# A change to a kernel

A Trainium2 kernel in Tile. Each change is traced through the code before it is run; then its result is given, and at the end why.

## The inputs

From the reference program:

~~~python
D_MODEL = 1024
BATCH = 1
SEQ = 512
DEPTH = 2
MIX_WIDTH = D_MODEL
HEAD_DIM = 64
N_HEADS_DIFF = MIX_WIDTH // (4 * HEAD_DIM)
N_HEADS_FOX = MIX_WIDTH // (2 * HEAD_DIM)
DIFF_WIDTH = N_HEADS_DIFF * 2 * HEAD_DIM
FOX_WIDTH = N_HEADS_FOX * HEAD_DIM
IN_WIDTH = 3 * DIFF_WIDTH + 3 * FOX_WIDTH + N_HEADS_FOX
ROT_DIM = HEAD_DIM // 4
ROPE_THETA = 500000.0
Q_BLOCK = 128
D_FF = ((8 * D_MODEL // 3 + 255) // 256) * 256
EPS = 1e-6
NEG_INF = -1e30
DEPTH_2 = 1
SB_HEADS = 8
SB_HEAD_DIM = 64
SB_WIDTH = SB_HEADS * SB_HEAD_DIM
HG_HEADS = 4
HG_KEY_DIM = 128
HG_VAL_DIM = 128
HG_KEY_WIDTH = HG_HEADS * HG_KEY_DIM
HG_WIDTH = HG_HEADS * HG_VAL_DIM
HG_CHUNK = 64
MIX_WIDTH_2 = SB_WIDTH + HG_WIDTH
FFN_HIDDEN = -(-8 * D_MODEL // (3 * 256)) * 256
IN_SIZES = (SB_WIDTH, SB_WIDTH, SB_WIDTH, HG_KEY_WIDTH, HG_KEY_WIDTH,
            HG_WIDTH, HG_WIDTH, D_MODEL, D_MODEL)
IN_WIDTH_2 = sum(IN_SIZES)
_drawn_inputs = setup_inputs
def setup_inputs(seed=0):
    out = dict(first_inputs(seed))
    for name, value in second_inputs(seed + 1).items():
        if name != "x":
            out[name + "_2"] = value
    return out
def setup_inputs(seed=0):
    import zlib
    import numpy as np
    out = dict(_drawn_inputs(seed))
    spreads = {}
    factors = {'norm1_g_2': 8.0,
     'q_norm_g_2': 26.425,
     'k_norm_g_2': 27.515,
     'lb_table_2': 8.0,
     'hg_norm_g_2': 8.0,
     'norm2_g_2': 7.617}
    for name, (base, spread) in spreads.items():
        noise = np.random.default_rng([zlib.crc32(name.encode()), seed]).standard_normal(out[name].shape)
        drawn = base * np.exp(spread * noise) if base else spread * noise
        out[name] = __import__('jax').numpy.asarray(drawn.astype(out[name].dtype))
    for name, factor in factors.items():
        out[name] = (out[name] * factor).astype(out[name].dtype)
    return out
~~~

## The kernel

This version passes the check below. Parts that the changes do not touch are left out, as marked.

~~~python
import math
from contextlib import ExitStack
import numpy as np
import concourse.bass as bass
import concourse.tile as tile
from concourse import mybir
from concourse._compat import with_exitstack
F32 = mybir.dt.float32
F32R = mybir.dt.float32r
BF16 = mybir.dt.bfloat16
I32 = mybir.dt.int32
U32 = mybir.dt.uint32
ALU = mybir.AluOpType
AF = mybir.ActivationFunctionType
AX = mybir.AxisListType
PSUM = bass.MemoryType.PSUM
P = 128
S = 512
NT = S // P
D = 1024
KD = D // P
HD = 64
DEPTH = 2
NDIFF = 4
NFOX = 8
# ... lines 26 to 29 left out
NEG = -1e30
ROT = 16
THETA = 500000.0
INPUTS = (
    "x", "positions", "attn_pre_g", "w_in", "forget_bias", "lam_q1", "lam_k1", "lam_q2", "lam_k2", "diff_sub_g",
    "w_out", "attn_post_g", "ffn_pre_g", "w_gate", "w_up", "w_down", "ffn_post_g", "norm1_g_2", "w_in_2",
    "q_norm_g_2", "k_norm_g_2", "lb_table_2", "hg_norm_g_2", "w_branch_2", "w_out_2", "norm2_g_2",
# ... lines 37 to 48 stand in the diff
        self.after, self.take, self.give = list(after), dict(take or {}), dict(give or {})
        self.ready = None
class Pipe:
    def __init__(self, caps, window=48):
        self.free = {k: [0.0] * n for k, n in caps.items()}
        self.main, self.fill, self.window = [], [], window
    def possible(self, op, t):
        for a in op.after:
            if a.ready is None:
                return None
            t = max(t, a.ready)
        for k, n in op.take.items():
            if len(self.free[k]) < n:
                return None
# ... lines 63 to 78 stand in the diff
            now += op.pe
            end = now
            if op.dve:
                dve = max(dve, now) + op.dve * SLACK
                end = dve
            if op.act:
                act = max(act, now) + op.act * SLACK
# ... lines 86 to 94 stand in the diff
    def __init__(self, ctx, tc, a, out, stop=None, dump=None):
        self.tc, self.nc, self.a, self.out = tc, tc.nc, a, out
        self.stop = stop
        self.dumps = dump
        e = lambda n, b, **k: ctx.enter_context(tc.tile_pool(name=n, bufs=b, **k))
        self.cp = e("const", 1)
        self.wp = e("w", 1)
        self.sp = e("slots", 1)
        self.small = e("small", 1)
        self.ps = e("ps", 1, space=PSUM)
        self.n = 0
    def nm(self, s):
        self.n += 1
        return f"{s}_{self.n}"
    def slot(self, name, dt=F32R):
        return self.sp.tile([P, 1024], dt, tag="S", name=self.nm(name), bufs=NSLOT)
# ... lines 111 to 117 stand in the diff
        return self.small.tile([P, w], F32, tag=name, name=self.nm(name), bufs=4)
    def bank(self, kind):
        bufs = {"g": 3, "l": 3, "t": 2}[kind]
        return self.ps.tile([P, 512], F32, tag=kind, name=self.nm("ps" + kind), bufs=bufs)
    def banks(self):
        return [self.bank("g" if t < 3 else "l") for t in range(NT)]
    def mm3(self, out, wh, wl, xh, xl, first, last):
        mm = self.nc.tensor.matmul
        mm(out, wh, xh, start=first, stop=False)
        mm(out, wh, xl, start=False, stop=False)
        mm(out, wl, xh, start=False, stop=last)
    def split(self, hi, lo, src, scale=None):
        nc = self.nc
        if scale is None:
            nc.scalar.activation(hi, src, AF.Copy)
            nc.vector.tensor_tensor(lo, src, _f(hi), op=ALU.subtract)
        else:
            nc.scalar.activation(hi, src, AF.Copy, scale=scale)
            nc.vector.scalar_tensor_tensor(lo, src, scale, _f(hi), op0=ALU.mult, op1=ALU.subtract)
    def wunit(self, src3):
        _, k, n = src3.shape
        raw = self.r1024("wr")[:, :k * n]
        self.nc.sync.dma_start(raw.rearrange("p (k n) -> p k n", k=k), src3)
        hi = self.wp.tile([P, 1024], F32R, tag="wh", name=self.nm("wh"), bufs=4)[:, :k * n]
        lo = self.wp.tile([P, 1024], F32R, tag="wl", name=self.nm("wl"), bufs=4)[:, :k * n]
        self.split(hi, lo, raw)
# ... lines 144 to 153 left out
    def rstd2(self, s0, s1, n):
        c = self.tiny("c", 1)
        self.nc.vector.tensor_scalar(c, s0, 1.0 / n, EPS, op0=ALU.mult, op1=ALU.add)
        u = self.tiny("u", 1)
        self.nc.vector.tensor_scalar(u, s1, 1.0 / n, c, op0=ALU.mult, op1=ALU.add)
        return self.pow_half(u, 1)
    def sumsq(self, src):
        ss = self.tiny("ss", 1)
        junk = self.sp.tile([P, 512], BF16, tag="junk", name=self.nm("junk"), bufs=1)
        self.nc.scalar.activation(junk, src, AF.Square, accum_out=ss)
        return ss
    def exp_ln_table(self, after=None):
        i = self.nc.scalar.preload_act_table_set("natural_log_exp_and_others")
        if after is not None:
            self.tc.add_manual_dep(i.ins, after.ins.name, mybir.DependencyInfo(
                mybir.DependencyClass.NoSync, mybir.DependencyReason.DATA), reason="activation table")
    def gain(self, src_row):
        g = self.sp.tile([P, 1024], F32, tag="gb", name=self.nm("gb"), bufs=2)
        self.nc.sync.dma_start(g, src_row.partition_broadcast(P))
        return g
    def constants(self):
        nc, a, cp = self.nc, self.a, self.cp
        c = lambda shape, dt, name: cp.tile(shape, dt, name=name)
        self.ident = c([P, P], F32, "ident")
        nc.sync.dma_start(self.ident, a["c_ident"])
        negm = self.f512("negm")[:, :2 * P].rearrange("p (m q) -> p m q", m=2)
# ... lines 180 to 187 stand in the diff
        nc.gpsimd.memset(self.mhalf, -0.5)
        self.one = c([P, 1], F32, "one")
        nc.vector.memset(self.one, 1.0)
    def rotary_tables(self):
        nc, a, cp = self.nc, self.a, self.cp
        pi_ = cp.tile([P, NT], I32, name="pos_i")
        nc.sync.dma_start(pi_, a["positions"].rearrange("o (t p) -> p (o t)", p=P))
        pf = cp.tile([P, NT], F32, name="pos_f")
        nc.vector.tensor_copy(pf, pi_)
        H = ROT // 2
        ang = cp.tile([P, NT, H], F32, name="ang")
# ... lines 199 to 207 left out
        tmp = self.f512("rot")
        used = [0]
        def t(n):
            used[0] += NT * H
            return tmp[:, used[0] - NT * H:used[0]]
# ... lines 213 to 238 left out
    def norm_to_T(self, x, g, hT, t):
        nc = self.nc
        r = self.rstd2(*[self.sumsq(x[h]) for h in range(2)], D)
        for half in range(2):
            xn = self.f512("xn")
            nc.vector.scalar_tensor_tensor(xn, x[half], r, g[:, half * 512:(half + 1) * 512], op0=ALU.mult, op1=ALU.mult)
            pt = self.bank("t")
# ... lines 246 to 251 left out
    def mm_T(self, ps, un, hT, ncol=P, tok=slice(0, S), ks=range(KD)):
# ... lines 253 to 256 left out
        ps = self.bank("g")
# ... lines 258 to 261 left out
    def proj_T_ops(self, w, c0, hT, then, **last):
        st = {}
        def mm(j):
            if j == 0:
                st["ps"] = self.bank("g")
            self.mm_T(st["ps"], st["un"], hT, ks=(2 * j, 2 * j + 1))
            if j == 3:
                then(st["ps"])
        ops = [self.load_op(st, "un", lambda: self.unit_T(w, c0, P))]
# ... lines 271 to 275 left out
    def proj_tok(self, w, c0, hT, evac, t_outer=False):
        for op in self.proj_tok_ops(w, c0, hT, evac, t_outer):
            op.fn()
    def proj_tok_ops(self, w, c0, hT, evac, t_outer=False, **last):
# ... lines 280 to 283 left out
        def mm(u, t):
            if t not in pss:
                pss[t] = self.bank("g" if t < 3 or t_outer else "l")
            un, ps = units[u], pss[t]
            for kk in range(2):
                k = 2 * u + kk
                mm_(ps, hT[0][:, k, tok(t)], un[0][:, kk, :], start=k == 0, stop=False)
                mm_(ps, hT[0][:, k, tok(t)], un[1][:, kk, :], start=False, stop=False)
                mm_(ps, hT[1][:, k, tok(t)], un[0][:, kk, :], start=False, stop=k == KD - 1)
            if u == 3:
                evac(t, ps)
        loads = [self.load_op(units, u, lambda u=u: self.wunit(src(u))) for u in range(4)]
        def op(u, t):
            o = Op(lambda: mm(u, t), pe=1.3, after=[loads[u]], **(last if u == 3 else {}))
            bank = "g" if t < 3 or t_outer else "l"
# ... lines 299 to 310 left out
    def out_tok_ops(self, w, chunks, first, finish, tail):
# ... lines 312 to 314 left out
        kept = [None] * NT
        pss = {}
        src = lambda u, half: w[u * 256:(u + 1) * 256, half * 512:(half + 1) * 512].rearrange("(k p) c -> p k c", p=P)
        def mm(ps, t, un, u):
            for kk in range(2):
                h, l = chunks[2 * u + kk]
                mm_(ps, h[:, tok(t)], un[0][:, kk, :], start=u == 0 and kk == 0, stop=False)
                mm_(ps, h[:, tok(t)], un[1][:, kk, :], start=False, stop=False)
                mm_(ps, l[:, tok(t)], un[0][:, kk, :], start=False, stop=u == nu - 1 and kk == 1)
# ... lines 324 to 333 left out
        order = [(0, u, t) for u in range(nu) for t in range(NT)] + [(1, u, t) for u in range(nu - tail) for t in range(NT)]
# ... lines 335 to 338 left out
        for half, u, t in order:
            while queue and queue[0] in list(loads)[:list(loads).index((half, u)) + 2]:
                steps.append(loads[queue.pop(0)])
            bank = "g" if t < 3 else "l"
# ... lines 343 to 372 left out
    def plain_add(self, dst, gnext=None, hT=None):
        nc = self.nc
        def half(t, ps, h):
            rows, cols = slice(t * P, (t + 1) * P), slice(h * 512, (h + 1) * 512)
# ... lines 377 to 381 left out
        def finish(t, x0, ps):
            x1 = half(t, ps, 1)
            if gnext is not None:
                self.norm_to_T([x0, x1], gnext, hT, t)
        return lambda t, ps: half(t, ps, 0), finish
    def ffn(self, wg, wu, wd, hT, first, finish):
# ... lines 388 to 390 left out
        def gated(f, pg, pu):
            nonlocal silu
            sg = self.f512("sg")
            silu = nc.scalar.activation(sg, pg, AF.Silu)
            nc.vector.tensor_tensor(sg, pu, sg, op=ALU.mult)
            s = self.slot("gT") if f < 18 else self.pT("gT")
            self.split(s[:, :512], s[:, 512:1024], sg)
            chunks.append((s[:, :512], s[:, 512:1024]))
        units = [self.unit_T(w, f * P, P) for f in range(2) for w in (wg, wu)]
        pss = [self.bank("g") for _ in units]
        for half in range(2):
            for ps, un in zip(pss, units):
                self.mm_T(ps, un, hT, tok=slice(half * 256, half * 256 + 256))
        for f in range(KF):
            if f < 2:
                gated(f, pss[2 * f], pss[2 * f + 1])
            else:
# ... lines 408 to 432 stand in the diff
        N = (i + 1) * P
        L = self.bank("l")
        mm = self.nc.tensor.matmul
# ... lines 436 to 444 stand in the diff
            for j in range(i + 1):
                o = self.pT_off(i) + j * P
                self.nc.tensor.matmul(O[:, i * width:(i + 1) * width], pt[:, o:o + P], v[j][:, cs], start=j == 0, stop=j == i)
        return O
    def head_norm(self, O, r0=None):
        nc = self.nc
        sq = self.f512("sq")
        nc.scalar.activation(sq, O, AF.Square)
        ss = self.tiny("ss4", 4)
        nc.vector.tensor_reduce(ss, sq.rearrange("p (i e) -> p i e", i=4), axis=AX.X, op=ALU.add)
        if r0 is not None:
            for _ in range(2):
                nc.vector.tensor_tensor(ss, ss, r0, op=ALU.mult)
        r = self.rstd(ss, P, 4)
        if r0 is not None:
            nc.vector.tensor_tensor(r, r, r0, op=ALU.mult)
        on = self.f512("on")
        self.rows_scaled(on.rearrange("p (i e) -> p i e", i=4), O.rearrange("p (i e) -> p i e", i=4), r)
# ... lines 463 to 485 stand in the diff
            self.nc.tensor.transpose(tp[:, i * P:(i + 1) * P], on[:, i * P:(i + 1) * P], self.ident)
        self.split(dst[:, :512], dst[:, 512:], tp, scale)
    def keep_tok(self, *args, **kw):
        kept, ops = self.keep_tok_ops(*args, **kw)
        for op in ops:
            op.fn()
        return kept
    def keep_tok_ops(self, w, c0, hT, name, fn=None, t_outer=False, **last):
        sl, kept = [], []
        def evac(t, ps):
            if t % 2 == 0:
                sl.append(self.slot(name, F32))
            kept.append(sl[t // 2][:, (t % 2) * 512:(t % 2 + 1) * 512])
            if fn is None:
                self.nc.scalar.activation(kept[t], ps, AF.Copy)
            else:
                fn(kept[t], ps)
        return kept, self.proj_tok_ops(w, c0, hT, evac, t_outer, **last)
    def first_layer(self, l, hT, out):
        nc, a = self.nc, self.a
        w = a["w_in"][l]
# ... lines 507 to 513 stand in the diff
            fb = self.small.tile([P, 1], F32, tag="fb", name=self.nm("fb"), bufs=2)[:NFOX]
            nc.sync.dma_start(fb, a["forget_bias"][l:l + 1, :].rearrange("o h -> h o"))
            z, e_, l_, c_ = (self.f512(x)[:NFOX] for x in ("fz", "fe", "fl", "fc"))
            nc.vector.tensor_scalar(z, pf[:NFOX], fb, None, op0=ALU.add)
            nc.vector.scalar_tensor_tensor(e_, z, -1.0, z, op0=ALU.mult, op1=ALU.min)
            nc.scalar.activation(e_, e_, AF.Exp)
            nc.scalar.activation(l_, e_, AF.Ln, bias=1.0)
            nc.vector.scalar_tensor_tensor(z, z, 0.0, l_, op0=ALU.min, op1=ALU.subtract)
            nc.vector.tensor_tensor_scan(c_, self.one[:NFOX].broadcast_to([NFOX, S]), z, 0.0, op0=ALU.mult, op1=ALU.add)
            cs, ncs = (self.pT(x)[:NFOX, :1024].rearrange("h (a n) -> h a n", a=2) for x in ("cs", "ncs"))
            self.split(cs[:, 0, :], cs[:, 1, :], c_)
            nc.scalar.activation(ncs, _f(cs), AF.Copy, scale=-1.0)
            for dst, src_ in ((Cq, cs), (Ck, ncs)):
                nc.sync.dma_start(dst.rearrange("a h n -> h a n"), _f(src_))
        lv, lt = [], self.f512("lv")
        for n in ("lam_q1", "lam_k1", "lam_q2", "lam_k2"):
            t_ = lt[:, len(lv) * HD:(len(lv) + 1) * HD]
            nc.sync.dma_start(t_, a[n][l].partition_broadcast(P))
            lv.append(t_)
        ls = self.tiny("ls", 4)
        for j in range(2):
            nc.vector.tensor_tensor(lv[2 * j], lv[2 * j], lv[2 * j + 1], op=ALU.mult)
            nc.vector.tensor_reduce(ls[:, j:j + 1], lv[2 * j], axis=AX.X, op=ALU.add)
        nc.scalar.activation(ls[:, 2:4], ls[:, 0:2], AF.Exp)
        lam = self.small.tile([P, 1], F32, tag="lam", name=self.nm("lam"), bufs=2)
        nc.vector.tensor_tensor(lam, ls[:, 2:3], ls[:, 3:4], op=ALU.subtract)
        nc.vector.tensor_scalar(lam, lam, -1.0, -lam_init, op0=ALU.mult, op1=ALU.add)
        gs = self.small.tile([P, 1], F32, tag="gs", name=self.nm("gs"), bufs=2)
        nc.sync.dma_start(gs, a["diff_sub_g"][l:l + 1, :].rearrange("o e -> e o"))
        nc.vector.tensor_scalar(gs, gs, 1.0 - lam_init, None, op0=ALU.mult)
        qk = [[], []]
        def rotary(t, ps, T, sc):
            if t == 0:
                T.extend(self.slot("dq") for _ in range(4))
# ... lines 548 to 555 stand in the diff
            nc.vector.tensor_tensor(q4, u, v_, op=ALU.add)
            return q
        def rotary_T(t, q, T):
            tp = self.bank("t")
            for c in range(4):
                nc.tensor.transpose(tp[:, c * P:(c + 1) * P], q[:, c * P:(c + 1) * P], self.ident)
            for c in range(4):
                self.split(T[c][:, tok(t)], T[c][:, 512 + t * P:512 + (t + 1) * P], tp[:, c * P:(c + 1) * P])
        def rotary_ops(side):
            c0, sc = ((0, HD ** -0.5), (512, 1.0))[side]
            qs = {}
            ops = self.proj_tok_ops(w, c0, hT, lambda t, ps: qs.__setitem__(t, rotary(t, ps, qk[side], sc)),
                                    act=0.6, dve=0.65, lat=LAT, give={})
            tail = ops[-4:]
            for t, o in enumerate(tail):
                o.take["f"] = 1
                if t == 0:
                    o.take["S"] = 4
            trs = [Op(lambda t=t: rotary_T(t, qs[t], qk[side]), pe=0.43, dve=0.8, act=0.8, lat=LAT, after=[tail[t]],
# ... lines 575 to 581 stand in the diff
                    rs.append(self.tiny("r4", 4))
                q, k = qk[0][h], qk[1][h]
                x = []
                for m in range(2):
                    rows = slice(m * HD, (m + 1) * HD)
                    L, N = self.logits(i, q[rows, :512], q[rows, 512:], k[rows, :512], k[rows, 512:], 0)
                    r = rs[0][:, i:i + 1] if m == 0 else self.tiny("r1", 1)
                    x.append((*self.softmax(L, N, r), r))
                (e0, s0, _), (e1, _, r1) = x
                c = self.tiny("lr", 1)
                nc.vector.tensor_scalar(c, r1, lam, s0, op0=ALU.mult, op1=ALU.mult)
                nc.vector.scalar_tensor_tensor(e0, e1, c, e0, op0=ALU.mult, op1=ALU.add)
                es[i] = e0, N
            def D(on):
                m = self.slot("mT")
# ... lines 597 to 607 stand in the diff
            return a, b, c, d
        fox = [None] * (NFOX // 2)
        def fox_qk(pr, side):
            c0, sc, C, r0 = ((1536 + pr * P, HD ** -0.5, Cq, HD), (2048 + pr * P, None, Ck, HD + 2))[side]
            return self.proj_T_ops(w, c0, hT, lambda ps: fox_split(pr, side, ps, sc, C, r0),
                                   act=1.2, dve=1.3, lat=3.0, take={"S": 2})
        def fox_split(pr, side, ps, sc, C, r0):
            hi = self.slot("fh").rearrange("p (a c) -> p a c", a=2)
            lo = self.slot("fl").rearrange("p (a c) -> p a c", a=2)
            nc.gpsimd.memset(_f(hi[HD:HD + 4]), 1.0)
            nc.sync.dma_start(_f(hi[r0:r0 + 2]), C[:, 2 * pr:2 * pr + 2, :])
            for b in range(2):
                self.split(hi[:HD, b, :], lo[:HD, b, :], ps[b * HD:(b + 1) * HD, :], sc)
# ... lines 621 to 651 stand in the diff
        rot = [rotary_ops(side) for side in range(2)]
        va, va_ops = self.keep_tok_ops(w, 1024, hT, "va", act=0.6, lat=LAT)
        va_ops[-4].take["S"] = va_ops[-2].take["S"] = 1
        fill += rot[0][0] + rot[1][0] + va_ops
        for pr in range(1, NFOX // 2):
            fill += fq[pr][0] + fq[pr][1]
        done = {}
        def add_fox(h):
# ... lines 660 to 667 stand in the diff
                x.after += rot[0][1] + rot[1][1]
            c.after += va_ops[-4:]
            if h == NDIFF - 1:
                c.give["S"] += 2
            done[h] = d
            pipe.main += self.stagger(a, b) + [c, d]
        for h in (0, 1):
            add_fox(h)
        pipe.main += rot[0][1] + rot[1][1]
        for h in range(NDIFF):
# ... lines 678 to 690 stand in the diff
    @staticmethod
    def stagger(a, b):
        return [a[0], a[1], b[0], a[2], b[1], a[3], b[2], b[3]]
    @staticmethod
    def lazy(make):
        box = []
        def get():
            if not box:
                box.append(make())
            return box[0]
        return get
    def first_block(self):
# ... lines 703 to 705 left out
        hT = self.new_hT()
        self.xs = x0
        for t in range(NT):
            self.norm_to_T(self.load_x(t), g, hT, t)
        self.rotary_tables()
        for l in range(DEPTH):
            gp, gn = self.gain(a["attn_post_g"][l]), self.gain(a["ffn_pre_g"][l])
            hT2 = self.new_hT()
            dst = self.xbuf[2 * l]
            self.first_layer(l, hT, lambda mT: self.out_tok_ops(a["w_out"][l], mT, *self.post_norm(gp, gn, hT2, dst), TAIL))
# ... lines 716 to 722 left out
            dst = self.xbuf[2 * l + 1]
# ... lines 724 to 733 left out
        nc.scalar.activation(e, e, AF.Exp, scale=-1.0)
        nc.scalar.activation(e, e, AF.Ln, bias=1.0)
        nc.vector.scalar_tensor_tensor(e, ps, 0.0, e, op0=ALU.min, op1=ALU.subtract)
# ... lines 737 to 774 left out
    def hg_ops(self, h, keys, after, iv, gg, finish):
        nc = self.nc
        mm = nc.tensor.matmul
# ... lines 778 to 784 left out
        def diagonal():
            t = self.pT("attn", F32)
            st["diag"], st["off"] = t[:, :S], t[:, S:]
            L = self.bank("l")
# ... lines 789 to 792 left out
        def scaled(m):
            kq, ps_ = st["kq"], st["ps"]
            X = self.f512("X")
# ... lines 796 to 808 left out
        def products(m):
            X, off = st.pop(m), st["off"]
            L = self.bank("l")
# ... lines 812 to 834 left out
        def out():
            where = {(0, 1): 0, (2, 3): 1, (0, 2): 2, (0, 3): 3, (1, 2): 4, (1, 3): 5}
            O = self.bank("t")
            for i in range(NT):
                for j in range(i + 1):
                    lhs = blk(st["diag"], i) if j == i else blk(st["off"], where[j, i])
                    mm(blk(O, i), lhs, iv[j][:, h * P:(h + 1) * P], start=j == 0, stop=j == i)
            on = self.head_norm(O)
            o4 = on.rearrange("p (i e) -> p i e", i=4)
            for t in range(NT):
                nc.gpsimd.tensor_tensor(o4[:, t, :], o4[:, t, :], gg[t][:, h * P:(h + 1) * P], op=ALU.mult)
            st["on"] = on
        ops = [Op(same, lat=1.5, after=after, take={"f": 1})]
        ops.append(Op(diagonal, pe=0.15, dve=0.6, after=ops, take={"l": 1, "pT": 1}, give={"l": 1, "f": 1}))
        s, ps = ops[0], []
        for m in (1 << b for b in range(9)):
            s = Op(lambda m=m: scaled(m), dve=0.7, act=0.7, lat=2.0, after=[s], take={"f": 1})
            pe = 0.43 if m < P else 0.45 if m == P else 0.9
            ps.append(Op(lambda m=m: products(m), pe=pe, dve=0.35 if m < P // 2 else 0, act=0 if m < P // 2 else 0.4, lat=0.5,
                         after=[s, ops[1]], take={"l": 1}, give={"l": 1, "f": 1}))
            ops += [s, ps[-1]]
        ps[-1].give["S"] = 2
        ops.append(Op(out, pe=2.2, dve=1.5, act=0.6, lat=LAT + 2.0, after=ps, take={"t": 1, "f": 2},
                      give={"t": 1, "pT": 1, "f": 1}))
        ops.append(Op(lambda: finish(st["on"]), pe=0.43, act=0.6, dve=0.7, lat=LAT, after=ops[-1:], take={"t": 1, "S": 1},
                      give={"t": 1, "f": 1}))
        return ops
    def stick(self, i, z, N):
# ... lines 863 to 865 left out
        nc.scalar.activation(l, l, AF.Exp, scale=-1.0)
        nc.scalar.activation(l, l, AF.Ln, bias=1.0)
        nc.vector.scalar_tensor_tensor(l, z[:, :N], 0.0, l, op0=ALU.max, op1=ALU.add)
        R = self.f512("sR", "e")[:, :N]
# ... lines 870 to 873 left out
    def second_block(self, hT):
# ... lines 875 to 894 left out
            return (self.proj_T_ops(w, 2048 + h * P, hT, key, act=3.3, dve=2.3, lat=LAT, take={"S": 2, "e": 2}, give={"e": 2})
                    + self.proj_T_ops(w, 1536 + h * P, hT, query, act=2.2, dve=1.2, lat=LAT, take={"e": 1}, give={"e": 1}))
# ... lines 897 to 902 left out
        vs, vs_ops = self.keep_tok_ops(w, 1024, hT, "vs", act=0.6, lat=LAT)
        for ops in gg_ops, vs_ops:
            for t in (0, 2):
                ops[t - 4].take["S"] = 1
        qk = [[], []]
        def norm_tok(t, ps, T):
            if t == 0:
                T.extend(self.slot("sq") for _ in range(4))
            q = self.f512("nq")
            nc.scalar.activation(q, ps, AF.Square)
            ss = self.tiny("ss8", 8)
            nc.vector.tensor_reduce(ss, q.rearrange("p (m c) -> p m c", m=8), axis=AX.X, op=ALU.add)
            self.rows_scaled(q.rearrange("p (m c) -> p m c", m=8), ps.rearrange("p (m c) -> p m c", m=8), self.rstd(ss, HD, 8))
            return q
        def norm_T(t, q, T, g):
            tp = self.bank("t")
            for c in range(4):
                nc.tensor.transpose(tp[:, c * P:(c + 1) * P], q[:, c * P:(c + 1) * P], self.ident)
            for c in range(4):
                self.split(T[c][:, tok(t)], T[c][:, 512 + t * P:512 + (t + 1) * P], tp[:, c * P:(c + 1) * P], g)
        def qk_ops(side):
            qs = {}
            ops = self.proj_tok_ops(w, side * 512, hT, lambda t, ps: qs.__setitem__(t, norm_tok(t, ps, qk[side])),
                                    act=0.6, dve=1.4, lat=LAT + 2, give={})
            tail = ops[-4:]
            for t, o in enumerate(tail):
                o.take["f"] = 1
                if t == 0:
                    o.take["S"] = 4
# ... lines 932 to 958 stand in the diff
            load = self.load_op(un, 0, lambda: self.wunit(wb[o:o + 512, c2 * 256:(c2 + 1) * 256].rearrange("(k p) c -> p k c", p=P)))
            def gated(cc, ps):
                sg[cc] = self.sigmoid(ps)
            def product(cc):
                ps = self.bank("g")
                cs = slice(cc * P, (cc + 1) * P)
                for k in range(4):
                    self.mm3(ps, un[0][0][:, k, cs], un[0][1][:, k, cs], src[k][:, :512], src[k][:, 512:], k == 0, k == 3)
                store(c2 * 2 + cc, ps, sg[cc])
            gates = []
            for cc in range(2):
                gates += self.proj_T_ops(w, c0 + (c2 * 2 + cc) * P, hT, lambda ps, cc=cc: gated(cc, ps), act=2.2, dve=0.6,
                                         lat=LAT, take={"e": 1})
            out = [Op(lambda cc=cc: product(cc), pe=2.56, after=[load, *after, gates[4], gates[9]], take={"g": 1}, give={"g": 1, "e": 1},
                      lat=LAT, **last) for cc in range(2)]
            return gates + [load], out
        zhg = []
        def keep(c, ps, sg):
            if c % 2 == 0:
                zhg.append(self.slot("zhg", F32))
            nc.vector.tensor_tensor(zhg[-1][:, (c % 2) * 512:(c % 2 + 1) * 512], ps, sg, op=ALU.mult)
        mixed = []
        def mix(c, ps, sg):
            nc.vector.tensor_tensor(sg, ps, sg, op=ALU.mult)
            nc.gpsimd.tensor_tensor(sg, sg, zhg[c // 2][:, (c % 2) * 512:(c % 2 + 1) * 512], op=ALU.add)
            m = self.slot("mx")
            self.split(m[:, :512], m[:, 512:], sg)
            mixed.append((m[:, :512], m[:, 512:]))
        pipe = Pipe({"g": 3, "l": 3, "t": 2, "S": NSLOT - 2, "e": 6, "f": 4, "pT": 4}, 200)
        gates = [gate_ops(h) for h in range(4)]
        hg = [self.hg_ops(h, lambda h=h: raw[h], gates[h], iv, gg, lambda on, h=h: hg_finish(h, on)) for h in range(4)]
        for x in hg:
            x[-2].after += gg_ops[-4:]
        hg[3][-2].give["S"] = 4
        q, k = qk_ops(0), qk_ops(1)
        for x in hg[:2] + [q[1]] + hg[2:] + [k[1]]:
            pipe.main += x
        stick = [stick_ops(h, q[1] + k[1]) for h in range(8)]
        for x in stick:
            pipe.main += x
        fill = gates[0] + gates[1] + gg_ops + gates[2] + gates[3] + q[0] + k[0] + vs_ops
        done = [x[-1] for x in hg]
        zb = [branch(c2, ohg, done, 4608, 512, keep, dve=0.6) for c2 in range(4)]
        for c2, (b, out) in enumerate(zb):
            out[0].take["S"] = 1
            fill += b + out
        zb[3][1][1].give["S"] = 4
        done = [x[-1] for x in stick if x]
        for c2 in range(4):
            b, out = branch(c2, osb, done, 3584, 0, mix, dve=1.2, act=0.6)
            for x in out:
# ... lines 1010 to 1016 stand in the diff
        self.out_tok(a["w_out_2"][0], mixed, *self.plain_add(dst, gn, hT2), TAIL)
        self.xs = dst
        self.ffn(a["w_ffn_gate_2"][0], a["w_ffn_up_2"][0], a["w_ffn_down_2"][0], hT2, *self.plain_add(self.out))
@with_exitstack
def body(ctx: ExitStack, tc: tile.TileContext, a: dict, out, stop=None):
    kn = Kern(ctx, tc, a, out, stop)
    dram = ctx.enter_context(tc.tile_pool(name="dram", bufs=1, space=bass.MemoryType.DRAM))
    kn.xbuf = [dram.tile([S, D], F32, name=f"xres{i}") for i in range(5)]
    kn.cbuf = [dram.tile([2, NFOX, S], F32, name=f"cbuf{i}") for i in range(4)]
    kn.constants()
    hT = kn.first_block()
    if hT is None:
        for t in range(NT):
# ... lines 1030 to 1058 left out
~~~

## The check

Each version is built for the chip and then run in the instruction-level simulator with its race detector on. The run must end, and the outputs must be finite and agree with the reference within bounds. A version can fail by a data race, a semaphore race, a deadlock, NaN or inf, wrong values, a read of memory that it has not written, or a refusal by the build. The simulator fills memory that was never written with NaN and refuses most reads of bytes that still belong to an earlier tile. Tile gives a tile its slot at its first write; tiles of one tag take their slots in the order in which the code first writes them, while other ready work may be reordered; a deadlock over slots is found when the kernel is built.

## Change 1, to the kernel above

~~~diff
--- before.py
+++ after.py
@@ -37,12 +37,19 @@
     "w_ffn_gate_2", "w_ffn_up_2", "w_ffn_down_2",
 )
 TAIL = 4
+RB = 5
+CAP, RATE, GIVE = 4.0, 1.3, 0.5
 SLACK, LAT = 1.1, 3.0
 MANUAL = 0
 NSLOT = 20
 LEVELS = [1, 2, 4, 8, 16, 32]
 def _f(ap):
     return ap.bitcast(F32)
+class Later:
+    def __init__(self, get):
+        self.get = get
+    def __getitem__(self, i):
+        return self.get(i)
 class Op:
     def __init__(self, fn, pe=0.0, dve=0.0, act=0.0, lat=0.0, after=(), take=None, give=None):
         self.fn, self.pe, self.dve, self.act, self.lat = fn, pe, dve, act, lat
@@ -63,16 +70,26 @@
             t = max(t, sorted(self.free[k])[n - 1])
         return t
     def run(self):
-        now = dve = act = 0.0
+        now = dve = act = credit = 0.0
         main, fill = list(self.main), list(self.fill)
+        rest = [sum(x.pe for x in main), sum(x.pe for x in fill)]
         while main or fill:
             best = None
-            for op in main[:self.window] + fill[:1]:
+            order = [(0, x) for x in main[:self.window]] + [(1, x) for x in fill[:1]]
+            for side, op in order:
                 t = self.possible(op, now)
+                if t is not None and side == 0 and op.pe > credit and fill:
+                    t = max(t, now + 1e-3)
                 if t is not None and (best is None or t < best[0]):
-                    best = t, op
-            now, op = best
-            (main if op in main[:self.window] else fill).remove(op)
+                    best = t, op, side
+            t, op, side = best
+            now = t if t > now + 2e-3 else now
+            if side == 0:
+                credit = max(0.0, credit - op.pe)
+            elif rest[1] > 0:
+                credit = min(CAP, credit + op.pe * RATE * max(rest[0], 0) / rest[1])
+            rest[side] -= op.pe
+            (main, fill)[side].remove(op)
             for k, n in op.take.items():
                 self.free[k] = sorted(self.free[k])[n:]
             op.fn()
@@ -86,9 +103,11 @@
                 end = max(end, act)
             op.ready = end + op.lat
             for k, n in op.give.items():
-                self.free[k] += [op.ready] * n
+                self.free[k] += [end + GIVE] * n
 def dve_us(n, rate=0.96):
     return 0.07 + n / rate / 1000
+def logit_us(n):
+    return max(0.107, n / 2400)
 def act_us(n):
     return 0.1 + n / 1200
 class Kern:
@@ -111,7 +130,7 @@
     def f512(self, name, tag="f"):
         return self.sp.tile([P, 512], F32, tag=tag, name=self.nm(name), bufs={"f": 4, "e": 6}[tag])
     def r1024(self, name):
-        return self.sp.tile([P, 1024], F32, tag="R", name=self.nm(name), bufs=5)
+        return self.sp.tile([P, 1024], F32, tag="R", name=self.nm(name), bufs=RB)
     def pT(self, name, dt=F32R):
         return self.sp.tile([P, 1280], dt, tag="pT", name=self.nm(name), bufs=4)
     def tiny(self, name, w=8):
@@ -180,8 +199,11 @@
         nc.sync.dma_start(negm, a["c_neg"].rearrange("m p q -> p m q"))
         self.identr = c([P, P], F32R, "identr")
         nc.vector.tensor_copy(self.identr, self.ident)
-        self.negr = c([P, 2, P], F32R, "negr")
-        nc.vector.tensor_copy(self.negr, negm)
+        self.negr = c([P, P], F32R, "negr")
+        nc.vector.tensor_copy(self.negr, negm[:, 1, :])
+        self.causal = c([P, S], F32, "causal")
+        nc.vector.memset(self.causal[:, :S - P], 0.0)
+        nc.vector.tensor_copy(self.causal[:, S - P:], negm[:, 0, :])
         self.lmask = c([P, len(LEVELS), P], U32, "lmask")
         nc.sync.dma_start(self.lmask, a["c_levels"].rearrange("m p q -> p m q"))
         self.mhalf = c([P, 8], F32, "mhalf")
@@ -408,25 +430,30 @@
                 gated(f, self.proj_T(wg, f * P, P, hT), self.proj_T(wu, f * P, P, hT))
         self.exp_ln_table(silu)
         self.out_tok(wd, chunks, first, finish, 4)
-    def transposed_weights(self, p, N, i, pt):
+    def transposed_weights(self, p, N, i, ph, pl=None):
+        nc = self.nc
         tp = self.bank("t")
         for j in range(i + 1):
-            self.nc.tensor.transpose(tp[:, j * P:(j + 1) * P], p[:, j * P:(j + 1) * P], self.ident)
+            nc.tensor.transpose(tp[:, j * P:(j + 1) * P], p[:, j * P:(j + 1) * P], self.ident)
         o = self.pT_off(i)
-        self.nc.scalar.activation(pt[:, o:o + N], tp[:, :N], AF.Copy)
+        if pl is None:
+            nc.scalar.activation(ph[:, o:o + N], tp[:, :N], AF.Copy)
+        else:
+            self.split(ph[:, o:o + N], pl[:, o:o + N], tp[:, :N])
     @staticmethod
     def pT_off(i):
         return P * (i * (i + 1) // 2)
-    def weight_ops(self, es, pt, a):
-        return [Op(lambda i=i: self.transposed_weights(*es[i], i, pt()), pe=0.107 * (i + 1), act=act_us((i + 1) * P), lat=LAT,
-                   after=[a[i]], take={"t": 1, **({"pT": 1} if i == 0 else {})}, give={"t": 1, "e": 1}) for i in range(NT)]
+    def weight_ops(self, es, pt, a, n=1):
+        return [Op(lambda i=i: self.transposed_weights(*es[i], i, *pt()), pe=0.107 * (i + 1), act=act_us((i + 1) * P), lat=LAT,
+                   dve=0 if n == 1 else dve_us((i + 1) * P), after=[a[i]], take={"t": 1, **({"pT": n} if i == 0 else {})},
+                   give={"t": 1, "e": 1}) for i in range(NT)]
     def softmax(self, L, N, r):
         nc = self.nc
         nm = self.tiny("nm", 1)
-        nc.vector.tensor_reduce(nm, L[:, :N], axis=AX.X, op=ALU.max, negate=True)
         e = self.f512("e", "e")[:, :N]
+        nc.vector.tensor_tensor_reduce(e, L[:, :N], self.causal[:, S - N:], -1.0, 3.0e38, op0=ALU.add, op1=ALU.min, accum_out=nm)
         s = self.tiny("se", 1)
-        nc.scalar.activation(e, L[:, :N], AF.Exp, bias=nm, accum_out=s)
+        nc.scalar.activation(e, e, AF.Exp, scale=-1.0, bias=nm, accum_out=s)
         nc.vector.reciprocal(r, s)
         return e, s
     def logits(self, i, qh, ql, kh, kl, strict, khe=None, qhe=None):
@@ -436,9 +463,19 @@
         qs = slice(i * P, N)
         mm(L[:, :N], (qhe if qhe is not None else qh)[:, qs], (khe if khe is not None else kh)[:, :N], start=True, stop=False)
         mm(L[:, :N], qh[:, qs], kl[:, :N], start=False, stop=False)
-        mm(L[:, :N], ql[:, qs], kh[:, :N], start=False, stop=False)
-        mm(L[:, qs], self.identr, self.negr[:, strict, :], start=False, stop=True)
+        mm(L[:, :N], ql[:, qs], kh[:, :N], start=False, stop=not strict)
+        if strict:
+            mm(L[:, qs], self.identr, self.negr, start=False, stop=True)
         return L, N
+    def pv_T(self, O, h, parts):
+        cs = slice(h * HD, (h + 1) * HD)
+        for i in range(NT):
+            for j in range(i + 1):
+                o = self.pT_off(i) + j * P
+                for n, (v, p) in enumerate(parts):
+                    self.nc.tensor.matmul(O[:HD, i * P:(i + 1) * P], v[j][:, cs], p[:, o:o + P],
+                                          start=j == 0 and n == 0, stop=j == i and n == len(parts) - 1)
+        return O[:HD]
     def pv_tok(self, pt, v, cs, width):
         O = self.bank("t")
         for i in range(NT):
@@ -463,23 +500,15 @@
         return on
     def rows_scaled(self, out, x, r):
         self.nc.vector.tensor_tensor(out, x, r.unsqueeze(2).broadcast_to(list(x.shape)), op=ALU.mult)
-    def pair_op(self, kept, h, pt, v, store, r=None, **kw):
+    def pair_op(self, kept, h, after, product):
         pr, b = divmod(h, 2)
         def C():
-            O = self.pv_tok(pt(), v, slice(h * HD, (h + 1) * HD), HD)[:, :4 * HD].rearrange("p (i e) -> p i e", i=4)
+            O = product()
             if b == 0:
-                kept[pr] = self.f512("pair")
-            dst = kept[pr].rearrange("p (i b e) -> p b i e", i=4, b=2)[:, b]
-            if r is None:
-                self.nc.scalar.activation(dst, O, AF.Copy)
-            else:
-                self.rows_scaled(dst, O, r())
-        c = Op(C, pe=1.15, act=0.35 if r is None else 0, dve=0 if r is None else 0.4, lat=LAT,
-               take={"t": 1, **({"f": 1} if b == 0 else {})}, give={"t": 1, "pT": 1}, **kw)
-        if b == 0:
-            return [c]
-        return [c, Op(lambda: store(pr, kept[pr]), pe=0.43, act=0.6, dve=0.7, lat=LAT, after=[c], take={"t": 1, "S": 1},
-                      give={"t": 1, "f": 1})]
+                kept[pr] = self.slot("pair")
+            rows = slice(b * HD, (b + 1) * HD)
+            self.split(kept[pr][rows, :512], kept[pr][rows, 512:], O)
+        return Op(C, pe=1.65, act=0.6, dve=0.7, lat=LAT, after=after, take={"t": 1, **({"S": 1} if b == 0 else {})}, give={"t": 1})
     def tok_to_T(self, on, dst, scale):
         tp = self.bank("t")
         for i in range(NT):
@@ -507,7 +536,13 @@
         tok = lambda t: slice(t * P, (t + 1) * P)
         lam_init = 0.8 - 0.6 * math.exp(-0.3 * l)
         mT = [None] * 8
-        vb = self.keep_tok(w, 2560, hT, "vb", t_outer=True)
+        vb = [], []
+        def v_evac(t, ps):
+            v = self.slot("vb")
+            self.split(v[:, :512], v[:, 512:], ps)
+            for half, x in enumerate(vb):
+                x.append(v[:, half * 512:(half + 1) * 512])
+        self.proj_tok(w, 2560, hT, v_evac, t_outer=True)
         Cq, Ck = self.cbuf[2 * l], self.cbuf[2 * l + 1]
         def forget():
             pf = self.proj_T(w, 3072, NFOX, hT)
@@ -548,8 +583,7 @@
             q = self.f512("q")
             nc.scalar.activation(q, ps, AF.Copy, scale=sc)
             q4 = q.rearrange("p (m c) -> p m c", m=8)[:, :, :ROT].rearrange("p m (a j) -> p m a j", a=2)
-            u = self.small.tile([P, 8, 2, 8], F32, tag="ru", name=self.nm("ru"), bufs=1)
-            v_ = self.small.tile([P, 8, 2, 8], F32, tag="rv", name=self.nm("rv"), bufs=1)
+            u, v_ = self.f512("rot", "e")[:, :2 * P].rearrange("p (x m a j) -> x p m a j", x=2, m=8, a=2)
             bc = lambda x: x[:, t].unsqueeze(1).broadcast_to([P, 8, 2, 8])
             nc.vector.tensor_tensor(u, q4, bc(self.cc), op=ALU.mult)
             nc.vector.tensor_tensor(v_, q4[:, :, ::-1, :], bc(self.ss), op=ALU.mult)
@@ -575,7 +609,7 @@
                       take={"t": 1}, give={"t": 1, "f": 1}) for t in range(NT)]
             return ops, trs
         def diff_head(h):
-            pt = self.lazy(lambda: self.pT("pt", F32))
+            pt = self.lazy(lambda: (self.pT("pt", F32),))
             es, rs = [None] * NT, []
             def A(i):
                 if i == 0:
@@ -597,11 +631,11 @@
                 mT[h] = (m[:, :512], m[:, 512:])
                 self.tok_to_T(on, m, gs)
             width = lambda i: (i + 1) * P
-            a = [Op(lambda i=i: A(i), pe=2 * (3 * width(i) + P) / 2400, dve=3 * dve_us(width(i)) + 0.25, act=2 * (act_us(width(i)) + 0.1), lat=LAT + 0.4, take={"l": 2, "e": 2},
+            a = [Op(lambda i=i: A(i), pe=6 * logit_us(width(i)), dve=3 * dve_us(width(i)) + 0.25, act=2 * (act_us(width(i)) + 0.1), lat=LAT + 0.4, take={"l": 2, "e": 2},
                     give={"l": 2, "e": 1}) for i in range(NT)]
             b = self.weight_ops(es, pt, a)
             on = []
-            c = Op(lambda: on.append(self.head_norm(self.pv_tok(pt(), va, slice(h * P, (h + 1) * P), P), rs[0])), pe=2.2, act=0.6,
+            c = Op(lambda: on.append(self.head_norm(self.pv_tok(pt()[0], va, slice(h * P, (h + 1) * P), P), rs[0])), pe=2.2, act=0.6,
                    dve=1.5, lat=LAT + 2.5, after=b, take={"t": 1, "f": 2}, give={"t": 1, "pT": 1, "f": 1})
             d = Op(lambda: D(on[0]), pe=0.43, act=0.6, dve=0.7, lat=LAT, after=[c], take={"t": 1, "S": 1}, give={"t": 1, "f": 1})
             c.give["S"] = 2
@@ -621,31 +655,32 @@
             if side == 0:
                 fox[pr] = []
             fox[pr].append((hi, lo))
-        pairs = {}
-        def fox_store(pr, on):
-            m = self.slot("mT")
-            mT[4 + pr] = (m[:, :512], m[:, 512:])
-            self.tok_to_T(on, m, None)
+        pairs = [None] * (NFOX // 2)
         def fox_head(h):
             pr, b_ = divmod(h, 2)
-            pt = self.lazy(lambda: self.pT("pt", F32))
-            es, rs = [None] * NT, []
+            pt = self.lazy(lambda: (self.pT("ph"), self.pT("pl")))
+            es = [None] * NT
             def A(i):
-                if i == 0:
-                    rs.append(self.tiny("r4", 4))
                 (qh, ql), (kh, kl) = fox[pr]
                 L, N = self.logits(i, qh[:HD, b_], ql[:HD, b_], kh[:HD, b_], kl[:HD, b_], 0,
                                    khe=kh[:HD + 4, b_], qhe=qh[:HD + 4, b_])
-                es[i] = self.softmax(L, N, rs[0][:, i:i + 1])[0], N
+                r = self.tiny("r1", 1)
+                e, _ = self.softmax(L, N, r)
+                nc.vector.tensor_scalar(e, e, r, None, op0=ALU.mult)
+                es[i] = e, N
+            def product():
+                ph, pl = pt()
+                return self.pv_T(self.bank("t"), h, ((vb[0], ph), (vb[0], pl), (vb[1], ph)))
             width = lambda i: (i + 1) * P
-            a = [Op(lambda i=i: A(i), pe=(3 * width(i) + P) / 2400, dve=dve_us(width(i)) + 0.1, act=act_us(width(i)) + 0.1,
+            a = [Op(lambda i=i: A(i), pe=3 * logit_us(width(i)), dve=dve_us(width(i)) + 0.1 + dve_us(width(i), 1.9), act=act_us(width(i)) + 0.1,
                     lat=LAT, take={"l": 1, "e": 1}, give={"l": 1}) for i in range(NT)]
-            b = self.weight_ops(es, pt, a)
-            c = self.pair_op(pairs, h, pt, vb, fox_store, lambda: rs[0], after=b)
+            b = self.weight_ops(es, pt, a, 2)
+            c = self.pair_op(pairs, h, b, product)
+            c.give["pT"] = 2
             if b_ == 1:
-                c[0].give["S"] = 4
+                c.give["S"] = 4
             return a, b, c
-        pipe = Pipe({"g": 3, "l": 3, "t": 2, "S": NSLOT - 2, "e": 6, "f": 4, "pT": 4})
+        pipe = Pipe({"g": 3, "l": 3, "t": 2, "S": NSLOT - 4, "e": 6, "f": 4, "pT": 4})
         fgt = Op(forget, pe=5.2, dve=5.0, act=4.0, lat=8.0, take={"g": 1}, give={"g": 1})
         fq = [[fox_qk(pr, side) for side in range(2)] for pr in range(NFOX // 2)]
         fill = [fgt, *fq[0][0], *fq[0][1]]
@@ -660,8 +695,8 @@
             a, b, c = fox_head(h)
             for x in a:
                 x.after += [fgt] + [fq[h // 2][side][-1] for side in range(2)]
-            done[4 + h // 2] = c[-1]
-            pipe.main += self.stagger(a, b) + c
+            done[4 + h // 2] = c
+            pipe.main += self.stagger(a, b) + [c]
         def add_diff(h):
             a, b, c, d = diff_head(h)
             for x in a:
@@ -678,13 +713,13 @@
             add_diff(h)
         for h in range(2, NFOX):
             add_fox(h)
-        o = out(mT)
+        o = out(Later(lambda i: mT[i] if i < 4 else (pairs[i - 4][:, :512], pairs[i - 4][:, 512:])))
         n = next(i for i, x in enumerate(o) if getattr(x, "key", (0, 0, 0))[0] == 1)
         for x in o[:n]:
             if hasattr(x, "key"):
                 x.after += [done[2 * x.key[1]], done[2 * x.key[1] + 1]]
         pipe.fill = fill + o[:n]
-        with (self.tc.manual_schedule(engines=MANUAL) if MANUAL else ExitStack()):
+        with (self.tc.manual_schedule(engines={mybir.EngineType.PE}) if MANUAL else ExitStack()):
             pipe.run()
         for x in o[n:]:
             x.fn()
@@ -932,27 +967,25 @@
             return ops, [Op(lambda t=t: norm_T(t, qs[t], qk[side], gq[side]), pe=0.43, dve=0.8, act=0.8, lat=LAT, after=[tail[t]],
                             take={"t": 1}, give={"t": 1, "f": 1}) for t in range(NT)]
         osb = [None] * 4
-        def stick_store(pr, on):
-            osb[pr] = self.slot("osb")
-            self.tok_to_T(on, osb[pr], None)
-        pairs = {}
         def stick_ops(h, after):
             pr, b_ = divmod(h, 2)
             rows = slice(b_ * HD, (b_ + 1) * HD)
-            pt = self.lazy(lambda: self.pT("pt", F32))
+            pt = self.lazy(lambda: (self.pT("pt", F32),))
             es = [None] * NT
             def A(i):
                 q, k = qk[0][pr], qk[1][pr]
                 L, N = self.logits(i, q[rows, :512], q[rows, 512:], k[rows, :512], k[rows, 512:], 1)
                 es[i] = self.stick(i, L, N), N
             width = lambda i: (i + 1) * P
-            a = [Op(lambda i=i: A(i), pe=(3 * width(i) + P) / 2400, dve=3 * dve_us(width(i)), act=4 * act_us(width(i)),
+            a = [Op(lambda i=i: A(i), pe=3 * logit_us(width(i)) + 0.107, dve=3 * dve_us(width(i)), act=4 * act_us(width(i)),
                     lat=LAT + 1, after=after, take={"l": 1, "e": 2}, give={"l": 1, "e": 1}) for i in range(NT)]
             b = self.weight_ops(es, pt, a)
-            c = self.pair_op(pairs, h, pt, vs, stick_store, after=b + vs_ops[-4:])
+            c = self.pair_op(osb, h, b + vs_ops[-4:], lambda: self.pv_T(self.bank("t"), h, ((vs, pt()[0]),)))
+            c.pe = 2.15
+            c.give["pT"] = 1
             if b_ == 1:
-                c[0].give["S"] = 2
-            return self.stagger(a, b) + c
+                c.give["S"] = 2
+            return self.stagger(a, b) + [c]
         wb = a["w_branch_2"][0]
         def branch(c2, src, after, c0, o, store, **last):
             un, sg = {}, {}
@@ -1010,7 +1043,8 @@
                 x.take["S"] = 1
             fill += b + out
         pipe.fill = fill
-        pipe.run()
+        with (self.tc.manual_schedule(engines={mybir.EngineType.PE}) if MANUAL else ExitStack()):
+            pipe.run()
         gn = self.gain(a["norm2_g_2"][0])
         hT2 = self.new_hT()
         dst = self.xbuf[4]
~~~

### Trace

**Step 1. Hunks in order.**
- Constants RB (5, the old value), CAP, RATE and GIVE; class `Later`.
- `Pipe.run` paces main against fill by credit, and gives become `end + GIVE`.
- `logit_us` is added; r1024 keeps 5 bufs.
- `negr` shrinks to [P,P]; `causal` [P,512] F32 is new.
- `transposed_weights` may split into two pT tiles.
- `softmax` uses `tensor_tensor_reduce`; `logits` adds the mask matmul only if strict.
- `pv_T` is new; `pair_op` writes an S slot directly.
- `vb` becomes four F32R hi/lo slots.
- Rotary temporaries move from ru/rv to tag "e".
- Fox heads normalise e, take 2 pT, and use `pv_T`. Pipe S is NSLOT-4.
- `out` gets a `Later`.
- Stick heads use `pv_T`; the second `pipe.run` is wrapped in a MANUAL test.

**Step 2. Space.** `causal` adds 2048 B per partition. `negr` loses 512 B, and ru and rv lose 512 B each. Growth is 512 B. RB and NSLOT are unchanged, and the total cannot be formed from the printed lines.

**Step 3. Does `softmax` compute the same thing?** `causal[:, :S - P]` is 0 and `causal[:, S - P:]` copies `negm[:, 0, :]`, the non-strict mask. For i=0, N=128, `causal[:, S - N:]` is columns 384:512, the diagonal mask alone. For i=1, N=256, it is 128 zeros then the mask. For i=3 it is the whole tile. So the mask always meets the diagonal block. Read as (in0 op0 in1) times -1.0, reduced by min from 3.0e38, e = -(L+mask) and nm = min e = -max. Then exp(-e + nm) = exp(L+mask-max). A masked entry is e = 1e30, giving exp(-1e30) = 0, finite. The initial 3.0e38 lies above 1e30 and below the fp32 maximum. One input is PSUM and one SBUF, within the limit of one PSUM tensor input the Trainium skill gives for VectorE. The argument order of the builder call is not printed, so the meaning rests on that reading.

**Step 4. Accumulation flags in `logits`.** Non-strict: three matmuls, the third with `stop=not strict` = True. Strict: the third has stop False and the mask matmul has stop True, over columns qs inside the opened range. `self.negr` now holds `negm[:, 1, :]`, the block strict=1 used to select. No other printed line indexes `negr`.

**Step 5. `pv_T` shapes and flags.** `transposed_weights` puts e[:, j].T, [key, query], at `pT_off(i) + jP`. pT_off is 0, 128, 384, 768, so the last end is 1280, the tile width. The product v[j][:, cs].T @ p is [64, 128 queries] at `O[:HD, i*P:(i+1)*P]`. For i=0 fox issues three matmuls, start on n=0 and stop on n=2. For i=3 it issues twelve, start on the first and stop on the last. Could the start of i=1 damage i=0? It clears bits, not data, over the bank, and group 0 is already closed on the same in-order queue; columns are disjoint. Hi·hi, hi·lo and lo·hi are all present: `((vb[0], ph), (vb[0], pl), (vb[1], ph))`. All are F32R. In stick both `vs` (F32 slot) and `pT("pt", F32)` are F32.

**Step 6. Partition shift in `pair_op`.** For b=1 the source is O[:64] and the destination rows 64:128. `split` runs the ACT copy, then VectorE subtracts with a PSUM input at partition 0 and an SBUF input at 64. Is that the two-quadrant hazard? It concerns two SBUF inputs; here one is PSUM, so it does not arise. Both halves write all 128 rows × 1024 columns before `out` or `branch` reads `[:, :512]` and `[:, 512:]`. `osb` is filled through `kept`, so `src[k]` in `branch` finds it.

**Step 7. Normalisation.** The fox output is no longer scaled after the product; instead `tensor_scalar(e, e, r, ...)` runs after `reciprocal(r, s)`. e is then the normalised weight. `r1` has 4 buffers and is consumed at once.

**Step 8. Rotary in tag "e".** 2·8·2·8 = 256 columns; the rearrange gives two [P,8,2,8] views, written before they are added. Unpacking relies on iterating an access pattern, which no printed line shows failing or working. The Pipe does not count this tile: could a seventh e block? It would need six live e tiles whose transposes are coded after `rotary_T` of the same t, since "t" tiles are served in code order. While rotary runs only heads 0 and 1 can be live, since diff heads wait on `rot[...][1]` and the later fox heads on their `fq`, which stands behind rotary in fill. Their weight ops stand earlier in main, become ready LAT after their logits, and need pT 2+2 = 4, which exist. `rotary_T` itself waits LAT after rotary. Those transposes therefore normally come first; a hang is remote.

**Step 9. S slots and order of C.** vb now holds 4 outside the pipe and S is 16. Takes: fq0 4, rot 8, va 2 make 14, pair 0 makes 15; head 1 gives 4 back. fq1 makes 15 again, then diff heads give 2 and take 1 each, and the last gives 2 more for va. Afterwards: pair0 1, fq1 4, mT 4 = 9; fq2 makes 13, pair 1 14, fq3's first side 16, and head 3's C gives 4. There is a suspicion: `c` of an odd head has no edge on the even head's, so if S were empty, `kept[pr]` would be None and the build would stop. By the pacing, fill earns main about one microsecond per microsecond, so heads 0 and 1 finish long before fq1, and the diff heads about when fq1 ends. S is not empty at head 0's or head 2's C.

**Step 10. The same in the second block.** S is 18: gates 8, gg 2, q and k 8 fill it, so vs waits for the hg heads to give. The hg chains stand first in main and start much earlier than vs in fill. Once they finish, q, k, vs and ohg hold 14, leaving room for pair 0 before the branch slots. Narrow, but not shown to fail.

**Step 11. pT and GIVE.** Fox takes 2 at i=0 and `c.give["pT"] = 2`; diff and stick take and give 1. `lazy` creates ph and pl together. GIVE alters only the modelled time; real waits come from the tracked accesses.

**Step 12. `Later`.** It has `__getitem__` only. `mm` indexes `chunks[2 * u + kk]` lazily; i=4 maps to pairs[0], and `done[4]` is overwritten by head 1's C, the later one. Lines 312 to 314, where `nu` may be set, are left out.

**Step 13. Pacing loop.** With main and fill both blocked, `best` would be None. A main op over credit still gets a finite t, so credit alone cannot stop the loop. When fill is empty, the credit test is skipped. With rest[1] at or below 0 the division is skipped.

**Step 14. Weighing.** Numerics, flags, shapes and partition rules hold on the printed lines. What remains is builder behaviour (unpacking an access pattern, `Later` without a length) and slot order. The riskiest new access is the odd head's half write into `kept[pr]`, closed by `kept[pr] = self.slot("pair")` at b == 0 running first. The forecast is a pass, with a build refusal or a slot deadlock as the likeliest alternatives.

Verdict before the run: it passes the check (chance of passing: 73 in 100).

### Result

The version deadlocked.

~~~text
DeadlockException: Deadlock detected!
Tile gb_780_3211 (needed by I-3212, InstDMACopy from kernel.py::191) is waiting for a slot of tag 'gb' of pool 'slots' (bufs=2); all of that tag's slots are held by gb_59_264, gb_60_266.
Tile pl_528_2137 (needed by I-2142, InstTensorTensor from kernel.py::152) is waiting for a slot of tag 'pT' of pool 'slots' (bufs=4); all of that tag's slots are held by ph_448_1888, ph_527_2136, pl_449_1889, pt_458_1920.
Tile pst_548_2204 (needed by I-2205, InstMatmult from kernel.py::437) is waiting for a slot of tag 't' of pool 'ps' (bufs=2); all of that tag's slots are held by pst_529_2138, pst_532_2156.
Tile e_560_2242 (needed by I-2243, InstCustomDveAnt from kernel.py::454) is waiting for a slot of tag 'e' of pool 'slots' (bufs=6); all of that tag's slots are held by e_469_1947, e_525_2130, e_536_2168, e_541_2180, e_546_2192, e_552_2217.
Tile psl_591_2379 (needed by I-2380, InstMatmult from kernel.py::464) is waiting for a slot of tag 'l' of pool 'ps' (bufs=3); all of that tag's slots are held by psl_557_2236, psl_569_2278, psl_580_2346.
Tile wh_680_2828 (needed by I-2830, InstActivation from kernel.py::151) is waiting for a slot of tag 'wh' of pool 'w' (bufs=4); all of that tag's slots are held by wh_607_2483, wh_610_2489, wh_654_2646, wh_672_2747.
Tile psg_625_2558 (needed by I-2559, InstMatmult from kernel.py::343) is waiting for a slot of tag 'g' of pool 'ps' (bufs=3); all of that tag's slots are held by psg_531_2149, psg_596_2391, psg_614_2527.
Tile x_730_3034 (needed by I-3035, InstDMACopy from kernel.py::388) is waiting for a slot of tag 'R' of pool 'slots' (bufs=5); all of that tag's slots are held by wr_679_2826, wr_695_2909, wr_699_2922, wr_702_2934, x_711_2963.
If the tiles on a line above must be live at the same time, raise bufs= for their tag or give some of them another tag.
  line 1089, in kernel: with tile.TileContext(nc) as tc:
~~~

## Trying a fix

The pT line decides: pl_528 waits, while ph_448, pl_449, pt_458 and its partner ph_527 hold all four slots. In `weight_ops` only `i == 0` takes pT, but `lazy` makes both tiles in whichever weight op runs first, and `b[1]` has no edge on `b[0]`. From pst_529_2138 to I-2142 the numbers fit two transposes, a copy and the subtract, hence i=1. With pT short, Pipe holds `b[0]` back and runs `b[1]`, uncounted, before the product that frees slots; stuck pst tiles then starve t. Taking `n=2` set it off. A repair must count pT before any weight op. Reserving before the logits also prevents unreserved heads filling "e". Diff and stick heads share `weight_ops`; stick reservations must follow every `diagonal`, which also takes pT.

~~~diff
--- before.py
+++ after.py
@@ -445,7 +445,10 @@
         return P * (i * (i + 1) // 2)
     def weight_ops(self, es, pt, a, n=1):
+        hold = Op(lambda: None, after=a[0].after, take={"pT": n})
+        for x in a:
+            x.after.append(hold)
         return [Op(lambda i=i: self.transposed_weights(*es[i], i, *pt()), pe=0.107 * (i + 1), act=act_us((i + 1) * P), lat=LAT,
-                   dve=0 if n == 1 else dve_us((i + 1) * P), after=[a[i]], take={"t": 1, **({"pT": n} if i == 0 else {})},
-                   give={"t": 1, "e": 1}) for i in range(NT)]
+                   dve=0 if n == 1 else dve_us((i + 1) * P), after=[a[i]], take={"t": 1},
+                   give={"t": 1, "e": 1}) for i in range(NT)] + [hold]
     def softmax(self, L, N, r):
         nc = self.nc
@@ -726,5 +729,5 @@
     @staticmethod
     def stagger(a, b):
-        return [a[0], a[1], b[0], a[2], b[1], a[3], b[2], b[3]]
+        return [*b[4:], a[0], a[1], b[0], a[2], b[1], a[3], b[2], b[3]]
     @staticmethod
     def lazy(make):
@@ -1027,5 +1030,5 @@
         for x in hg[:2] + [q[1]] + hg[2:] + [k[1]]:
             pipe.main += x
-        stick = [stick_ops(h, q[1] + k[1]) for h in range(8)]
+        stick = [stick_ops(h, q[1] + k[1] + [x[1] for x in hg]) for h in range(8)]
         for x in stick:
             pipe.main += x
~~~

Every weight op now follows a reservation through its logits, so no pT tile is coded before the product that returns its slots, and a head holding "e" already owns pT. Two fox heads or four one-slot heads fit the four slots. The order of later operations shifts, so S could run short before an even head's product, and the uncounted rotary tile in "e" remains. Pacing makes both unlikely, but a hidden fault is possible. Chance of passing: 72 in 100.

The patched version passed the check.

The pass confirms that reserving pT before use clears the deadlock; it was not run on a chip. The patch cures the fault but adds more order than this fault needed, giving up logits that ran ahead of a free slot. "A repair must count pT before any weight op" is too strict: ordering i=1 to i=3 after i=0, which carries the take, would close this hole too. "must follow every `diagonal`" is unproven: no run tested those edges alone.

## Why change 1 failed

For the count to hold when the slots run short, an op that carries a take must be ordered before every other op that can create the tile. `Pipe.possible` refuses an op whose take does not fit, and `run` passes on to others in the window, so position in `main` gives no order. The rule comes from the code and the message. Before the change each head took one tile, so a slip needed four heads holding pT at once; that this spared these lines is likely.

On a chip. The build stops while the instructions are being ordered, so no program exists and nothing reaches a chip.

The trace in hindsight. Step 11 went wrong: "Fox takes 2 at i=0 ... `lazy` creates ph and pl together." It checked that takes and gives balance, and assumed that i=0 runs first. `after=[a[i]]` ties each weight op only to its own logits, and with three `pT` counted as taken, `len(self.free[k]) < n` refuses i=0 for n=2 and does not bar i=1. Those printed lines show the hole. The step also says that GIVE "alters only the modelled time"; `run` picks ops by that time, so GIVE can change the order in which the ops are coded.

Step 14 forecast a pass and took the odd head's half write for the riskiest access; it named a slot deadlock only as an alternative, without this path to it. The patched version keeps that half write and passes.

To carry over. When a change raises the number of slots a scheduled op takes, check that the op carrying the take must be issued before every other op that can create the tile lazily. A balance of takes and gives does not show it when the scheduler may skip an op that does not fit.
